# A change to a kernel

A Trainium2 kernel in Tile. Each change is traced through the code before it is run; then its result is given, and at the end why.

## The inputs

From the reference program:

~~~python
D_MODEL = 1024
BATCH = 1
SEQ = 256
DEPTH = 2
DEC_BATCH = 1
DEC_SEQ = 256
PAST_LEN = 128
N_MIXERS = 2
N_ATTN_LAYERS = (DEPTH + 1) // 2
N_CONV_LAYERS = DEPTH // 2
ATTN_HEAD_DIM = 128
ATTN_HEADS = D_MODEL // ATTN_HEAD_DIM
WINDOWS = (128, 512, 2048)
DILATIONS = (1, 4, 16)
N_GROUPS = len(WINDOWS)
QKV_COLS = N_GROUPS * 3 * ATTN_HEADS * ATTN_HEAD_DIM
ROPE_THETA = 500000.0
ROT_DIM = ATTN_HEAD_DIM // 4
NEG_INF = -1e30
CONV_WIDTH = 3
PEER_HEADS = 8
PEER_N_KEYS = 128
PEER_N_EXPERTS = PEER_N_KEYS * PEER_N_KEYS
PEER_QUERY_DIM = 256
PEER_HALF = PEER_QUERY_DIM // 2
PEER_TOPK = 16
PEER_CHUNK = 128
PLE_DIM = 256
DEEPNORM_ALPHA = (2.0 * DEPTH) ** 0.25
DEEPNORM_BETA = (8.0 * DEPTH) ** -0.25
LN_EPS = 1e-5
kernel_name = "hybrid_dilated_attn_shortconv_peer_encoder"
_drawn_inputs = setup_inputs
def setup_inputs(seed: int = 0) -> dict:
    key = jax.random.key(seed)
    ks = jax.random.split(key, 20)
    f32 = jnp.float32
    D = D_MODEL
    nrm = lambda k, shape, scale: jax.random.normal(k, shape, f32) * scale
    return {
        "x_prompt": nrm(ks[0], (BATCH, SEQ, D), 1.0),
        "x_sample": nrm(ks[1], (DEC_BATCH, DEC_SEQ, D), 1.0),
        "p_prompt": nrm(ks[2], (DEPTH, BATCH, SEQ, PLE_DIM), 1.0),
        "p_sample": nrm(ks[3], (DEPTH, DEC_BATCH, DEC_SEQ, PLE_DIM), 1.0),
        "attn_w_qkv": nrm(ks[4], (N_ATTN_LAYERS, D, QKV_COLS), D ** -0.5),
        "attn_w_out": nrm(ks[5], (N_ATTN_LAYERS, ATTN_HEADS * ATTN_HEAD_DIM, D), DEEPNORM_BETA * (ATTN_HEADS * ATTN_HEAD_DIM) ** -0.5),
        "conv_w_in": nrm(ks[6], (N_CONV_LAYERS, D, 3 * D), D ** -0.5),
        "conv_kernel": nrm(ks[7], (N_CONV_LAYERS, CONV_WIDTH, D), CONV_WIDTH ** -0.5),
        "conv_w_out": nrm(ks[8], (N_CONV_LAYERS, D, D), DEEPNORM_BETA * D ** -0.5),
        "peer_w_query": nrm(ks[9], (DEPTH, D, PEER_HEADS * PEER_QUERY_DIM), D ** -0.5),
        "peer_sub_keys": nrm(ks[10], (DEPTH, PEER_HEADS, 2, PEER_N_KEYS, PEER_HALF), PEER_HALF ** -0.5),
        "peer_u": nrm(ks[11], (DEPTH, PEER_N_EXPERTS, D), D ** -0.5),
        "peer_v": nrm(ks[12], (DEPTH, PEER_N_EXPERTS, D), DEEPNORM_BETA * PEER_HEADS ** -0.5),
        "ln1_gain": 1.0 + nrm(ks[13], (DEPTH, D), 0.01),
        "ln1_bias": nrm(ks[14], (DEPTH, D), 0.01),
        "ln2_gain": 1.0 + nrm(ks[15], (DEPTH, D), 0.01),
        "ln2_bias": nrm(ks[16], (DEPTH, D), 0.01),
        "ple_w_proj": nrm(ks[17], (DEPTH, PLE_DIM, D), PLE_DIM ** -0.5),
        "ple_w_gate": nrm(ks[18], (DEPTH, D, D), D ** -0.5),
    }
def setup_inputs(seed=0):
    import zlib
    import numpy as np
    out = dict(_drawn_inputs(seed))
    spreads = {}
    factors = {'ln1_gain': 3.403, 'ln1_bias': 3.407, 'ln2_gain': 3.801, 'ln2_bias': 4.009}
    for name, (base, spread) in spreads.items():
        noise = np.random.default_rng([zlib.crc32(name.encode()), seed]).standard_normal(out[name].shape)
        drawn = base * np.exp(spread * noise) if base else spread * noise
        out[name] = __import__('jax').numpy.asarray(drawn.astype(out[name].dtype))
    for name, factor in factors.items():
        out[name] = (out[name] * factor).astype(out[name].dtype)
    return out
~~~

## The kernel

This version passes the check below.

~~~python
import math
from contextlib import ExitStack
import concourse.bass as bass
import concourse.tile as tile
from concourse import mybir
from concourse._compat import with_exitstack
F32 = mybir.dt.float32
F8 = mybir.dt.float8e4
F16 = mybir.dt.float16
I32 = mybir.dt.int32
U32 = mybir.dt.uint32
AF = mybir.ActivationFunctionType
ALU = mybir.AluOpType
AX = mybir.AxisListType
P = 128
D = 1024
S = 256
NT = S // P
KC = D // P
H = 8
HD = 128
NG = 3
RH = 16
PH = 8
NK = 128
TOPK = 16
NSEL = PH * TOPK
ALPHA = 4.0 ** 0.25
EPS = 1e-5
SCALE = 1.0 / math.sqrt(HD)
RECTS = ((0, 1, 16), (1, 1, 8), (2, 2, 5), (4, 4, 3), (8, 8, 1))
NC_ = sum(na * n for _, na, n in RECTS)
WB = 1024
DEPTH = 2
CH = 16
TG = 16
GSC = 32768.0
ONE8 = 0x42600000
GB = 8
UR = 5
@with_exitstack
def encoder_trunk(ctx: ExitStack, tc: tile.TileContext, A: dict):
    nc = tc.nc
    ep = ctx.enter_context
    PS = bass.MemoryType.PSUM
    cp = ep(tc.tile_pool(name="const", bufs=1))
    stp = ep(tc.tile_pool(name="state", bufs=1))
    gp = ep(tc.tile_pool(name="gather", bufs=GB))
    kp = ep(tc.tile_pool(name="k2", bufs=6))
    pav = ep(tc.tile_pool(name="pav", bufs=2, space=PS))
    drp = ep(tc.tile_pool(name="drp", bufs=2, space=bass.MemoryType.DRAM))
    sp = ep(tc.tile_pool(name="small", bufs=2))
    n_ = [0]
    def T(pool, shape, tag, dt=F32, bufs=None):
        n_[0] += 1
        kw = {} if bufs is None else {"bufs": bufs}
        return pool.tile(shape, dt, name=f"{tag}_{n_[0]}", tag=tag, **kw)
    def k2(shape, pool=None):
        n = 1
        for v in shape:
            n *= v
        t = T(pool or kp, [P, 512], "k2")[:, :n]
        if len(shape) == 2:
            t = t.rearrange("p (a b) -> p a b", b=shape[1])
        return t
    ident = T(cp, [P, P], "ident")
    nc.scalar.dma_start(ident, A["ident"])
    iota = T(cp, [P, NC_], "iota")
    iota16 = T(cp, [P, CH, 2 * TG], "iota16", F16)
    iotaj = T(cp, [P, NK // 4], "iotaj", F16)
    def load_iotas():
        nc.scalar.dma_start(iota, A["iota"].broadcast_to([P, NC_]))
        nc.scalar.dma_start(iota16.rearrange("p a b -> p (a b)"), A["iota16"].broadcast_to([P, CH * 2 * TG]))
        nc.scalar.dma_start(iotaj, A["iotaj"].broadcast_to([P, NK // 4]))
    class Env:
        pass
    def wload(e, src, n=WB):
        raw = e.raw()[:, :n]
        nc.sync.dma_start(raw, src)
        return raw
    def mm(out, a, b, first, last):
        nc.tensor.matmul(out, a, b, start=first, stop=last)
    def wblocks(e, name, nb, cols=512):
        kpb = WB // cols
        src = A[name]
        for b in range(src.shape[1]):
            w = wload(e, src[nb, b])
            yield b * kpb, kpb, w.rearrange("p (c n) -> p c n", n=cols)
    def token_major_steps(e, xt, name, nb, ps, kcs=KC):
        ps += [e.mm() for _ in range(NT)]
        for c0, n, w in wblocks(e, name, nb):
            for t in range(NT):
                for c in range(n):
                    kc = c0 + c
                    mm(ps[t], xt[:, kc, t * P:(t + 1) * P], w[:, c], kc == 0, kc == kcs - 1)
            yield 2.5
    def token_major(e, xt, name, nb, kcs=KC):
        ps = []
        for _ in token_major_steps(e, xt, name, nb, ps, kcs):
            pass
        return ps
    def col_major(e, xt, name, cb):
        ps = e.mm()[:, :S]
        for c0, n, w in wblocks(e, name, cb, cols=P):
            for kc in range(KC):
                mm(ps, w[:, kc], xt[:, kc], kc == 0, kc == KC - 1)
        return ps
    def transpose_x(e, x, xt, natural=False):
        for t in range(NT):
            for half in range(2):
                pt = e.tr([4, P])
                for j in range(4):
                    kc = half * 4 + j
                    nc.tensor.transpose(pt[:, j], x[t][:, kc * P:(kc + 1) * P], ident)
                if not natural:
                    nc.scalar.activation(xt[:, half * 4:half * 4 + 4, t * P:(t + 1) * P], pt, AF.Copy)
                else:
                    for j in range(4):
                        o = xt[:, half * 4 + j].rearrange("p (q a b) -> p b a q", q=16, a=4, b=4)[:, 2 * t:2 * t + 2]
                        nc.scalar.activation(o, pt[:, j].rearrange("p (b a q) -> p b a q", b=2, a=4, q=16), AF.Copy)
        return xt
    def ln_params(e, which, i):
        g, b = e.ln(), e.ln()
        nc.scalar.dma_start(g, A[f"{which}_gain"][i:i + 1, :].broadcast_to([P, D]))
        nc.scalar.dma_start(b, A[f"{which}_bias"][i:i + 1, :].broadcast_to([P, D]))
        return g, b
    def layer_norm(xs, g, b):
        n = len(xs)
        mv = T(sp, [P, NT, 2], "lnmv")[:, :n]
        for t in range(n):
            st = T(sp, [P, 2, 6], "lnst")
            for c in range(2):
                nc.vector.bn_stats(st[:, c], xs[t][:, c * 512:(c + 1) * 512])
            nc.vector.bn_aggr(mv[:, t], st)
        ve, sd, r, a = (T(sp, [P, NT], f"ln{k}")[:, :n] for k in "vsra")
        nc.scalar.activation(ve, mv[:, :, 1], AF.Copy, bias=EPS)
        nc.scalar.activation(sd, ve, AF.Sqrt)
        nc.vector.reciprocal(r, sd)
        for t in range(n):
            q, v, w = (z[:, t:t + 1] for z in (r, ve, a))
            nc.scalar.activation(w, q, AF.Copy, scale=q)
            nc.scalar.activation(w, w, AF.Copy, scale=v)
            nc.scalar.activation(w, w, AF.Copy, scale=-0.5, bias=1.5)
            nc.scalar.activation(q, q, AF.Copy, scale=w)
        for t in range(n):
            x = xs[t]
            nc.vector.scalar_tensor_tensor(x, x, mv[:, t, 0:1], g, op0=ALU.subtract, op1=ALU.mult)
            nc.vector.scalar_tensor_tensor(x, x, r[:, t:t + 1], b, op0=ALU.mult, op1=ALU.add)
    def out_proj(e, x, ops, name, early=None):
        for nb in range(2):
            if nb == 0 and early:
                ps, steps = early
                for _ in steps:
                    pass
            else:
                ps = token_major(e, ops, name, nb)
            for t in range(NT):
                o = x[t][:, nb * 512:(nb + 1) * 512]
                nc.vector.scalar_tensor_tensor(o, o, ALPHA, ps[t], op0=ALU.mult, op1=ALU.add)
    def attention(e, g, x):
        ap = e.attn
        xt = e.xt()
        first = e.mask is None
        for kb in range(0, KC, 2):
            nc.scalar.dma_start(xt[:, kb:kb + 2].rearrange("p c s -> p (c s)"), A[f"xT{g}"][:, kb * S:(kb + 2) * S])
        if first:
            e.mask = T(ap, [P, NT, 512], "mask", bufs=1)
            e.rope = T(ap, [P, NT, 2, 2 * RH], "rope", bufs=1)
            nc.scalar.dma_start(e.rope, A["rope"])
        mask, rope = e.mask, e.rope
        ot = e.xt()
        done = {}
        def project(hp):
            base = (hp // 2) * 9 + (0 if hp % 2 == 0 else 5)
            qkT = T(ap, [P, NG, 4, S], "qkT", bufs=2)
            for gr in range(NG):
                ps = token_major(e, xt, "w_qkv", base + gr)
                for t in range(NT):
                    st = e.k2([4, HD])
                    nc.scalar.activation(st, ps[t].rearrange("p (a d) -> p a d", d=HD), AF.Copy)
                    c = rope[:, t, 0].unsqueeze(1).to_broadcast([P, 4, 2 * RH])
                    m1 = T(ap, [P, 4, 2 * RH], "rm1", bufs=2)
                    m2 = T(ap, [P, 4, 2 * RH], "rm2", bufs=2)
                    nc.gpsimd.tensor_tensor(m1, st[:, :, :2 * RH], c, op=ALU.mult)
                    for hf in range(2):
                        sn = rope[:, t, 1, hf * RH:(hf + 1) * RH].unsqueeze(1).to_broadcast([P, 4, RH])
                        nc.gpsimd.tensor_tensor(m2[:, :, hf * RH:(hf + 1) * RH], st[:, :, (1 - hf) * RH:(2 - hf) * RH], sn, op=ALU.mult)
                    nc.gpsimd.tensor_tensor(st[:, :, :2 * RH], m1, m2, op=ALU.add)
                    pt = e.tr([4, P])
                    for j in range(4):
                        nc.tensor.transpose(pt[:, j], st[:, j], ident)
                    nc.scalar.activation(qkT[:, gr, :, t * P:(t + 1) * P], pt, AF.Copy)
                yield 11
            v01 = T(ap, [P, NT, 2, 2, HD], "v01", bufs=2)
            ps = token_major(e, xt, "w_qkv", base + 3)
            for t in range(NT):
                nc.scalar.activation(v01[:, t].rearrange("p a b d -> p (a b d)"), ps[t], AF.Copy)
            yield 11
            if hp % 2 == 0:
                v2 = T(ap, [P, NT, 4, HD], "v2", bufs=2)
                ps = token_major(e, xt, "w_qkv", base + 4)
                for t in range(NT):
                    nc.scalar.activation(v2[:, t].rearrange("p a d -> p (a d)"), ps[t], AF.Copy)
                yield 11
            else:
                v2 = done[hp - 1][2]
            done[hp] = qkT, v01, v2
        def attend(hp):
            qkT, v01, v2 = done[hp]
            def scores(hh, t):
                sl = slice(t * P, (t + 1) * P)
                sc = e.sc([512])
                nc.tensor.matmul(sc[:, 0:256], qkT[:, 0, hh, sl], qkT[:, 0, 2 + hh], start=True, stop=True)
                nc.tensor.matmul(sc[:, 256:384], qkT[:, 1, hh, sl], qkT[:, 1, 2 + hh, sl], start=True, stop=True)
                nc.tensor.matmul(sc[:, 384:512], qkT[:, 2, hh, sl], qkT[:, 2, 2 + hh, sl], start=True, stop=True)
                pr = e.k2([4, P])
                prf = pr.rearrange("p a b -> p (a b)")
                nc.vector.scalar_tensor_tensor(prf, sc, SCALE, mask[:, t], op0=ALU.mult, op1=ALU.add)
                nm = T(sp, [P, 1], "nm")
                nc.vector.tensor_reduce(nm, prf, axis=AX.X, op=ALU.max, negate=True)
                den = T(sp, [P, 1], "den")
                nc.scalar.activation(prf, prf, AF.Exp, bias=nm, accum_out=den)
                rd = T(sp, [P, 1], "rd")
                nc.vector.reciprocal(rd, den)
                nc.scalar.activation(prf, prf, AF.Copy, scale=rd)
                return pr
            def values(hh, t, pr):
                h = hp * 2 + hh
                sl = slice(t * P, (t + 1) * P)
                pt = e.tr([4, P])
                for j in range(4):
                    nc.tensor.transpose(pt[:, j], pr[:, j], ident)
                pT = e.k2([4, P])
                nc.scalar.activation(pT, pt, AF.Copy)
                ov = e.sc([512])
                vs = (v01[:, 0, 0, hh], v01[:, 1, 0, hh], v01[:, t, 1, hh], v2[:, t, (hp % 2) * 2 + hh])
                for j in range(4):
                    nc.tensor.matmul(ov[:, :P], vs[j], pT[:, j], start=j == 0, stop=j == 3)
                nc.scalar.activation(ot[:, h, sl], ov[:, :P], AF.Copy)
            held = []
            for hh in range(2):
                for t in range(NT):
                    held.append((hh, t, scores(hh, t)))
                    if len(held) > AHEAD:
                        values(*held.pop(0))
                    yield 2.5
            for z in held:
                values(*z)
        yield from project(0)
        if first:
            nc.scalar.dma_start(mask, A["mask"])
            load_iotas()
        for t in range(NT):
            nc.scalar.dma_start(x[t], A[f"x{g}"][t])
        for hp in range(H // 2):
            if hp + 1 < H // 2:
                nxt = project(hp + 1)
                for cost in attend(hp):
                    yield cost
                    yield next(nxt, 0.0)
                yield from nxt
            else:
                ps = []
                steps = token_major_steps(e, ot, "w_out", 0, ps)
                for u, cost in enumerate(attend(hp)):
                    yield cost
                    if u < EARLY:
                        yield next(steps)
        out_proj(e, x, ot, "w_out", (ps, steps))
        yield 22
    def conv(e, x):
        xt = transpose_x(e, x, e.xt2(), natural=True)
        bounce = e.bounce
        if bounce:
            hd = T(drp, [P, KC, S], "hd")
        else:
            ht = e.xt()
        ck = T(sp, [P, KC, 3], "ck", bufs=1)
        nc.scalar.dma_start(ck, A["convk"])
        nat = lambda z: z.rearrange("p (q a b) -> p b a q", q=16, a=4, b=4)
        po = lambda z: z.rearrange("p (b a q) -> p b a q", q=16, a=4, b=4)
        for m in range(KC):
            ps = col_major(e, xt, "c_in", 3 * m)
            gc = k2([S])
            nc.scalar.activation(gc, ps, AF.Copy)
            ps = col_major(e, xt, "c_in", 3 * m + 1)
            hb = k2([S + 2])
            nc.gpsimd.memset(hb[:, 0:1], 0.0)
            nc.gpsimd.memset(hb[:, S + 1:S + 2], 0.0)
            nc.vector.tensor_mul(hb[:, 1:S + 1], gc, ps)
            cv = k2([S])
            nc.scalar.activation(cv, hb[:, 0:S], AF.Copy, scale=ck[:, m, 0:1])
            nc.vector.scalar_tensor_tensor(cv, hb[:, 1:S + 1], ck[:, m, 1:2], cv, op0=ALU.mult, op1=ALU.add)
            nc.vector.scalar_tensor_tensor(cv, hb[:, 2:S + 2], ck[:, m, 2:3], cv, op0=ALU.mult, op1=ALU.add)
            ps = col_major(e, xt, "c_in", 3 * m + 2)
            if bounce:
                hv = k2([S])
                nc.vector.tensor_mul(po(hv), nat(cv), nat(ps))
                nc.scalar.dma_start(hd[:, m], hv)
            else:
                nc.vector.tensor_mul(cv, cv, ps)
                nc.scalar.activation(po(ht[:, m]), nat(cv), AF.Copy)
            yield 10
        if bounce:
            ht = e.xt()
            for kb in range(0, KC, 4):
                nc.sync.dma_start(ht[:, kb:kb + 4], hd[:, kb:kb + 4])
        out_proj(e, x, ht, "c_out")
        yield 28
    def route(e, i, xt, need_t):
        kb = f"{int(need_t)}"
        eis = [[T(sp, [P, 2 * TOPK], f"ei{kb}{t}{nb}", I32, bufs=1) for nb in range(4)] for t in range(NT)] if not need_t else None
        efs = [T(sp, [P, NSEL], f"ef{kb}{t}", bufs=1) for t in range(NT)]
        gts = [T(sp, [P, PH, TOPK], f"gate{kb}{t}", bufs=1) for t in range(NT)]
        for nb in range(4):
            keys = k2([4, NK])
            nc.scalar.dma_start(keys, A[f"keys{i}"][nb])
            qT = [k2([2, S]) for _ in range(2)]
            for j in range(4):
                nc.scalar.activation(qT[j // 2][:, j % 2], col_major(e, xt, f"w_q{i}", 4 * nb + j), AF.Copy)
            for t in range(NT):
                pk = e.sc([4, NK])
                for j in range(4):
                    nc.tensor.matmul(pk[:, j], qT[j // 2][:, j % 2, t * P:(t + 1) * P], keys[:, j], start=True, stop=True)
                sc = k2([4, NK])
                nc.scalar.activation(sc, pk, AF.Copy)
                sv = T(sp, [P, 2, 2, TOPK], "sv")
                si = T(sp, [P, 2, 2, TOPK], "si", U32)
                for j in range(4):
                    s, v, x = sc[:, j], sv[:, j // 2, j % 2], si[:, j // 2, j % 2]
                    nc.vector.max(v[:, 0:8], s)
                    nc.vector.max_index(x[:, 0:8], v[:, 0:8], s)
                    nc.vector.match_replace(s, v[:, 0:8], s, -3.0e38)
                    nc.vector.max(v[:, 8:16], s)
                    nc.vector.max_index(x[:, 8:16], v[:, 8:16], s)
                sif = T(sp, [P, 2, 2, TOPK], "sif", bufs=SB)
                nc.scalar.activation(sif[:, :, 0], si[:, :, 0], AF.Copy, scale=float(NK))
                nc.scalar.activation(sif[:, :, 1], si[:, :, 1], AF.Copy)
                cand = T(sp, [P, 2, NC_], "cand")
                ci = T(sp, [P, 2, NC_], "ci", bufs=SB)
                for dst, src, eng in ((cand, sv, nc.vector), (ci, sif, nc.gpsimd)):
                    off = 0
                    for a0, na, n in RECTS:
                        for h in range(2) if na > 1 and n > 1 else (slice(0, 2),):
                            if na > 1 and n > 1:
                                eng.tensor_tensor(dst[:, h, off:off + na * n].rearrange("p (a b) -> p a b", b=n),
                                                  src[:, h, 1, 0:n].unsqueeze(1).to_broadcast([P, na, n]),
                                                  src[:, h, 0, a0:a0 + na].unsqueeze(2).to_broadcast([P, na, n]), op=ALU.add)
                            elif n > 1:
                                eng.tensor_tensor(dst[:, :, off:off + n], src[:, :, 1, 0:n], src[:, :, 0, a0:a0 + 1].to_broadcast([P, 2, n]), op=ALU.add)
                            else:
                                eng.tensor_tensor(dst[:, :, off:off + na], src[:, :, 0, a0:a0 + na], src[:, :, 1, 0:1].to_broadcast([P, 2, na]), op=ALU.add)
                        off += na * n
                fv = T(sp, [P, 2, TOPK], "fv")
                fi = T(sp, [P, 2, TOPK], "fi", U32)
                for h in range(2):
                    c = cand[:, h]
                    nc.vector.max(fv[:, h, 0:8], c)
                    nc.vector.max_index(fi[:, h, 0:8], fv[:, h, 0:8], c)
                    nc.vector.match_replace(c, fv[:, h, 0:8], c, -3.0e38)
                    nc.vector.max(fv[:, h, 8:16], c)
                    nc.vector.max_index(fi[:, h, 8:16], fv[:, h, 8:16], c)
                fif = T(sp, [P, 2, TOPK], "fif")
                nc.scalar.activation(fif, fi, AF.Copy)
                ef = efs[t][:, nb * 32:(nb + 1) * 32]
                for h in range(2):
                    for k in range(TOPK):
                        junk = T(sp, [P, NC_], "junk", bufs=2)
                        lk = nc.gpsimd if k >= LKP else nc.vector
                        lk.scalar_tensor_tensor(junk, iota, fif[:, h, k:k + 1], ci[:, h], op0=ALU.is_equal, op1=ALU.mult,
                                                       accum_out=ef[:, h * TOPK + k:h * TOPK + k + 1])
                if not need_t:
                    nc.vector.tensor_copy(eis[t][nb], ef)
                gt = gts[t][:, 2 * nb:2 * nb + 2]
                nf = T(sp, [P, 2], "nf")
                gs = T(sp, [P, 2], "gsum")
                nc.scalar.activation(nf, fv[:, :, 0], AF.Copy, scale=-1.0)
                for h in range(2):
                    nc.scalar.activation(gt[:, h], fv[:, h], AF.Exp, bias=nf[:, h:h + 1], accum_out=gs[:, h:h + 1])
                nc.vector.reciprocal(gs, gs)
                for h in range(2):
                    nc.scalar.activation(gt[:, h], gt[:, h], AF.Copy, scale=gs[:, h:h + 1])
                yield RCOST
        if not need_t:
            return eis, gts
        iT = T(stp, [P, NT, P], "iT", F16)
        jT = T(stp, [P, NT, P], "jT", F16)
        vT = T(stp, [P, NT, P], "vT")
        gT = T(stp, [P, 2, NT, P], "gT", F16)
        for t in range(NT):
            pk = k2([4, NSEL])
            ij = [pk[:, k].bitcast(I32) for k in range(3)]
            nc.vector.tensor_copy(ij[2], efs[t])
            nc.vector.tensor_scalar(ij[0], ij[2], 7, None, op0=ALU.logical_shift_right)
            nc.vector.tensor_scalar(ij[1], ij[2], 2, NK // 4 - 1, op0=ALU.logical_shift_right, op1=ALU.bitwise_and)
            nc.vector.tensor_scalar(ij[2], ij[2], 3, 26, op0=ALU.bitwise_and, op1=ALU.logical_shift_left)
            nc.vector.tensor_scalar(ij[2], ij[2], ONE8, None, op0=ALU.bitwise_or)
            pt = e.tr([4, P])
            for k in range(2):
                f = pk[:, 3] if k == 0 else efs[t]
                nc.vector.tensor_copy(f, ij[k])
                nc.tensor.transpose(pt[:, k], f, ident)
            nc.tensor.transpose(pt[:, 2], pk[:, 2], ident)
            nc.tensor.transpose(pt[:, 3], gts[t].rearrange("p a b -> p (a b)"), ident)
            nc.vector.tensor_copy(iT[:, t], pt[:, 0])
            nc.vector.tensor_copy(jT[:, t], pt[:, 1])
            nc.scalar.activation(vT[:, t], pt[:, 2], AF.Copy)
            nc.scalar.activation(gT[:, 0, t], pt[:, 3], AF.Copy, scale=GSC)
            nc.vector.scalar_tensor_tensor(gT[:, 1, t], pt[:, 3], GSC, gT[:, 0, t], op0=ALU.mult, op1=ALU.subtract)
        return [z.rearrange("p t c -> p (t c)") for z in (iT, jT, vT)] + [gT.rearrange("p q t c -> p q (t c)")]
    def gather(tab, idx):
        t = T(gp, [P, D], "g")
        nc.gpsimd.indirect_dma_start(out=t, out_offset=None, in_=tab, in_offset=bass.IndirectOffsetOnAxis(ap=idx, axis=0))
        return t
    def peer_gather(i, x, sel, done):
        u, v = A[f"u{i}"], A[f"v{i}"]
        eis, gts = sel
        def index(t, c):
            return eis[t][c // 32][:, c % 32:c % 32 + 1]
        def up(t, h):
            dots = T(sp, [P, TOPK], "dots", bufs=2)
            for k in range(TOPK):
                r = gather(u, index(t, h * TOPK + k))
                nc.vector.scalar_tensor_tensor(r, r, 1.0, x[t], op0=ALU.mult, op1=ALU.mult, accum_out=dots[:, k:k + 1])
                if k % 4 == 3:
                    yield GCOST
            cf = T(sp, [P, TOPK], "cf", bufs=2)
            nc.scalar.activation(cf, dots, AF.Gelu)
            nc.vector.tensor_mul(cf, cf, gts[t][:, h])
            cfs[t, h] = cf
        def down(t, h):
            cf = cfs.pop((t, h))
            if h == 0:
                acc[t] = T(stp, [P, D], "acc")
            for k in range(TOPK):
                r = gather(v, index(t, h * TOPK + k))
                c = cf[:, k:k + 1]
                if h == 0 and k == 0:
                    nc.vector.tensor_scalar(acc[t], r, c, None, op0=ALU.mult)
                else:
                    nc.vector.scalar_tensor_tensor(acc[t], r, c, acc[t], op0=ALU.mult, op1=ALU.add)
                if k % 4 == 3:
                    yield GCOST
            if h == PH - 1:
                nc.vector.scalar_tensor_tensor(x[t], x[t], ALPHA, acc[t], op0=ALU.mult, op1=ALU.add)
                done(t)
        cfs, acc = {}, {}
        yield 0.0
        steps = [(t, h) for t in range(NT) for h in range(PH)]
        yield from up(*steps[0])
        for n, step in enumerate(steps):
            if n + 1 < len(steps):
                yield from up(*steps[n + 1])
            yield from down(*step)
    def dense_u(e, i, xt, hid, b0):
        for b in range(2):
            w = wload(e, A[f"uT{i}"][b0 + b]).rearrange("p (c n) -> p c n", n=P)
            for kc in range(KC):
                mm(hid[:, b], w[:, kc], xt[:, kc], kc == 0, kc == KC - 1)
    def dense_pre(e, i, xt, pre):
        for p in range(NPRE):
            if p % 4 == 0:
                store = T(e.xp, [P, 4, 2, S], "x")
            hid = T(e.pout, [P, 512], "out").rearrange("p (a b) -> p a b", b=S)
            dense_u(e, i, xt, hid, 2 * p)
            nc.scalar.activation(store[:, p % 4], hid, AF.Gelu)
            pre.append(store[:, p % 4])
            yield 0.0
    def peer_dense(e, i, xt, sel, spill, newx, pre):
        dp = e.dense
        iT, jT, vT, gT = sel
        out = [[T(e.pout, [P, 512], "out") for _ in range(2)] for _ in range(NT)]
        nblk = NK
        pend = None
        def down(hid, G, pr, b0):
            if hid is None:
                hs = pre[b0 // 2]
            else:
                hs = T(dp, [P, 2, S], "hs", bufs=2)
                nc.scalar.activation(hs, hid, AF.Gelu)
            nc.vector.scalar_tensor_tensor(hs, hs, 1.0 / GSC, G[:, 2 * pr:2 * pr + 2], op0=ALU.mult, op1=ALU.mult)
            for b in range(2):
                blk = b0 + b
                w = wload(e, A[f"v{i}"][blk * P:(blk + 1) * P, :])
                for t in range(NT):
                    for n in range(2):
                        mm(out[t][n], hs[:, b, t * P:(t + 1) * P], w[:, n * 512:(n + 1) * 512], blk == 0, blk == nblk - 1)
        Jw = T(dp, [P, S, NK // 4], "J", I32, bufs=1)
        for tg in range(S // TG // 2):
            ts = slice(tg * 2 * TG, (tg + 1) * 2 * TG)
            bc = [P, 2 * TG, NK // 4]
            eq = T(dp, [P, 2 * CH * 2 * TG], "I0", F16, bufs=2).rearrange("p (a b) -> p a b", b=NK // 4)
            nc.vector.tensor_tensor(eq, iotaj.unsqueeze(1).to_broadcast(bc), jT[:, ts].unsqueeze(2).to_broadcast(bc), op=ALU.is_equal)
            nc.vector.tensor_tensor(Jw[:, ts], eq, vT[:, ts].unsqueeze(2).to_broadcast(bc), op=ALU.mult)
        J = Jw.rearrange("p a b -> p (a b)").bitcast(F8).rearrange("p (a b) -> p a b", b=NK)
        yield 30
        def scatter(c):
            G = T(dp, [P, CH, S], "G", bufs=2)
            ic = T(dp, [P, S], "ic", F16, bufs=1)
            nc.vector.tensor_scalar(ic, iT, float(-c * CH), None, op0=ALU.add)
            for tg in range(S // TG):
                ts = slice(tg * TG, (tg + 1) * TG)
                if tg % 2 == 0:
                    t2 = slice(tg * TG, (tg + 2) * TG)
                    I1 = T(dp, [P, CH, 2 * TG], "I1", F16, bufs=1)
                    I0w = T(dp, [P, 2 * CH * 2 * TG], "I0", F16, bufs=2).rearrange("p (q a b) -> p q a b", q=2, a=CH)
                    nc.vector.tensor_tensor(I1, iota16, ic[:, t2].unsqueeze(1).to_broadcast([P, CH, 2 * TG]), op=ALU.is_equal)
                    bc = [P, 2, CH, 2 * TG]
                    nc.vector.tensor_tensor(I0w, I1.unsqueeze(1).to_broadcast(bc), gT[:, :, t2].unsqueeze(2).to_broadcast(bc), op=ALU.mult)
                I0 = I0w[:, :, :, (tg % 2) * TG:(tg % 2 + 1) * TG]
                ps = T(e.phid, [P, 512], "hid").rearrange("p (a q b) -> p a q b", q=2, b=CH)
                gv = G[:, :, ts]
                if c < SCU:
                    for k in range(TG):
                        for q in range(2):
                            nc.tensor.matmul(ps[:, k, 0], J[:, tg * TG + k], I0[:, q, :, k], start=q == 0, stop=q == 1)
                    nc.scalar.activation(gv, ps[:, :, 0].rearrange("p a b -> p b a"), AF.Copy)
                    yield G
                    continue
                for k in range(TG):
                    nc.tensor.matmul(ps[:, k], J[:, tg * TG + k], I0[:, :, :, k], start=True, stop=True)
                nc.scalar.activation(gv, ps[:, :, 0].rearrange("p a b -> p b a"), AF.Copy)
                nc.vector.tensor_tensor(gv, gv, ps[:, :, 1].rearrange("p a b -> p b a"), op=ALU.add)
                yield G
        G = None
        for G in scatter(0):
            pass
        yield 15
        for c in range(nblk // CH):
            nxt = scatter(c + 1) if c + 1 < nblk // CH else iter(())
            Gn = None
            for pr in range(CH // 2):
                b0 = c * CH + 2 * pr
                if len(pre) > b0 // 2:
                    hid = None
                else:
                    hid = T(e.phid, [P, 512], "hid").rearrange("p (a b) -> p a b", b=S)
                    dense_u(e, i, xt, hid, b0)
                if pend:
                    down(*pend)
                pend = (hid, G, pr, b0)
                Gn = next(nxt, Gn)
                Gn = next(nxt, Gn)
                yield 13
            G = Gn
        down(*pend)
        x = newx()
        for t in range(NT):
            nc.sync.dma_start(x[t], spill[t])
            for n in range(2):
                o = x[t][:, n * 512:(n + 1) * 512]
                nc.vector.scalar_tensor_tensor(o, o, ALPHA, out[t][n], op0=ALU.mult, op1=ALU.add)
        return x
    def ple(e, g, i, x, which):
        pt = e.pt()
        nc.sync.dma_start(pt, A[f"pT{g}"][i].rearrange("p (c s) -> p c s", s=S))
        project = lambda nb: token_major(e, pt, f"w_p{i}", nb, kcs=2)
        pp = project(0) if e.deep else None
        if which:
            norms(e, which, i, x)
        xt = transpose_x(e, x, e.xt())
        for nb in range(2):
            if nb:
                pp = project(nb) if e.deep else None
            ps = token_major(e, xt, f"w_g{i}", nb)
            sg = []
            for t in range(NT):
                s = k2([512])
                nc.scalar.activation(s, ps[t], AF.Sigmoid)
                sg.append(s)
            pp = pp or project(nb)
            for t in range(NT):
                o = x[t][:, nb * 512:(nb + 1) * 512]
                nc.vector.tensor_mul(sg[t], sg[t], pp[t])
                nc.vector.tensor_add(o, o, sg[t])
                if i == DEPTH - 1:
                    nc.sync.dma_start(A[f"out{g}"][t][:, nb * 512:(nb + 1) * 512], o)
            yield 15
    def norms(e, which, i, x):
        gb = ln_params(e, which, i)
        layer_norm(x, *gb)
    def finish(e, g, i, x, norm=True):
        yield from ple(e, g, i, x, "ln2" if norm else None)
    p1 = ExitStack()
    p2 = ExitStack()
    def newbx():
        return T(stp, [P, KC, S], "bx1T")
    env = {}
    SCU = 1
    NPRE = 8
    AHEAD = 1
    EARLY = 0
    PFIRST = True
    LKP = 16
    SB = 2
    R1 = 8
    KAB = 4
    def ring(pool, shape, tag, dt=F32, bufs=None):
        return lambda: T(pool, shape, tag, dt, bufs)
    def psring(pool, tag):
        def f(shape):
            n = 1
            for v in shape:
                n *= v
            z = T(pool, [P, 512], tag)[:, :n]
            return z.rearrange("p (a b) -> p a b", b=shape[1]) if len(shape) == 2 else z
        return f
    def open1():
        e = Env()
        e.mask = None
        e.attn = p1.enter_context(tc.tile_pool(name="attn", bufs=2))
        w = p1.enter_context(tc.tile_pool(name="w1", bufs=R1))
        xp = p1.enter_context(tc.tile_pool(name="xt1", bufs=2))
        pm = p1.enter_context(tc.tile_pool(name="pm1", bufs=3, space=PS))
        ptr = p1.enter_context(tc.tile_pool(name="pt1", bufs=3, space=PS))
        e.raw = e.ln = ring(w, [P, WB], "raw")
        e.xt = ring(xp, [P, KC, S], "x")
        e.mm, e.tr, e.sc = ring(pm, [P, 512], "mm"), psring(ptr, "tr"), psring(ptr, "tr")
        ka = p1.enter_context(tc.tile_pool(name="k2a", bufs=KAB))
        e.k2 = lambda shape: k2(shape, ka)
        env[1] = e
    def open2():
        p1.close()
        w = p2.enter_context(tc.tile_pool(name="w2", bufs=4))
        xp = p2.enter_context(tc.tile_pool(name="xt2", bufs=2))
        dp = p2.enter_context(tc.tile_pool(name="dense", bufs=2))
        po = p2.enter_context(tc.tile_pool(name="po2", bufs=4, space=PS))
        ph = p2.enter_context(tc.tile_pool(name="ph2", bufs=2, space=PS))
        a = Env()
        a.bounce = True
        a.deep = False
        a.pt = lambda: k2([2, S])
        a.raw = a.ln = ring(w, [P, WB], "raw")
        a.xt = a.xt2 = ring(xp, [P, KC, S], "x")
        a.mm, a.tr, a.sc = ring(pav, [P, 512], "av"), psring(pav, "av"), psring(pav, "av")
        b = Env()
        b.bounce = False
        b.deep = PFIRST
        b.pt = lambda: T(dp, [P, 2, S], "hs", bufs=2)
        b.mm, b.tr, b.sc = ring(po, [P, 512], "out"), psring(ph, "hid"), psring(ph, "hid")
        b.dense, b.pout, b.phid, b.xp = dp, po, ph, xp
        b.raw = b.ln = ring(dp, [P, WB], "ur", bufs=UR)
        b.xt = ring(xp, [P, KC, S], "x")
        b.xt2 = ring(dp, [P, KC, S], "G")
        env["a"], env["b"] = a, b
    GCOST = 6.0
    T0B = 280.0
    RCOST = 21.0
    PM = -10000.0
    PRT = -12000.0
    PF = -8000.0
    PB = -8000.0
    PD = -10000.0
    PG = 0.0
    pri = [PM, PB]
    def thread_a():
        x = [T(stp, [P, D], f"xa{t}") for t in range(NT)]
        e = env[1]
        for i in range(DEPTH):
            pri[0] = PM
            if i == 0:
                yield from attention(e, 0, x)
            else:
                e = env["a"]
                yield from conv(e, x)
            norms(e, "ln1", i, x)
            pri[0] = PRT
            yield 0.0
            xt = transpose_x(e, x, newbx() if i == 0 else e.xt())
            sel = yield from route(e, i, xt, False)
            pri[0] = PG
            gb = [None]
            def done(t):
                if gb[0] is None:
                    gb[0] = ln_params(env["a"], "ln2", i)
                layer_norm([x[t]], *gb[0])
            yield from peer_gather(i, x, sel, done)
            pri[0] = PM
            yield from finish(env["a"], 0, i, x, False)
    def thread_b():
        def newx():
            z = T(env["b"].dense, [P, CH, S], "G", bufs=2).rearrange("p a b -> p (a b)")
            return [z[:, t * D:(t + 1) * D] for t in range(NT)]
        for i in range(DEPTH):
            pri[1] = PB
            if i == 0:
                e = r = env[1]
                x = [T(e.attn, [P, D], f"y{t}", bufs=1) for t in range(NT)]
                yield from attention(e, 1, x)
            else:
                e = r = env["b"]
                yield from conv(e, x)
            norms(e, "ln1", i, x)
            spill = T(drp, [NT, P, D], "spill")
            bxt = transpose_x(e, x, newbx())
            for t in range(NT):
                nc.sync.dma_start(spill[t], x[t])
            if i == 0:
                open2()
                r = env["b"]
            pre = []
            pg = dense_pre(env["b"], i, bxt, pre)
            rg = route(r, i, bxt, True)
            while True:
                try:
                    cost = next(rg)
                except StopIteration as z:
                    sel = z.value
                    break
                next(pg, None)
                yield cost
            e = env["b"]
            for _ in pg:
                yield 6.0
            pri[1] = PD
            x = yield from peer_dense(e, i, bxt, sel, spill, newx, pre)
            pri[1] = PF
            yield 0.0
            yield from finish(e, 1, i, x)
    open1()
    th = [[0.0, thread_a(), 0], [T0B, thread_b(), 1]]
    while th:
        cur = min(th, key=lambda z: z[0])
        tc.cur_priority = int((cur[0] + pri[cur[2]]) * 1000)
        try:
            cur[0] += next(cur[1])
        except StopIteration:
            th.remove(cur)
    p2.close()
def _tok_order():
    import numpy as np
    t = np.arange(S)
    return np.argsort((t % 4) * 64 + ((t // 4) % 4) * 16 + t // 16, kind="stable")
def _layout(inputs):
    import numpy as np
    order = _tok_order()
    inv = {k: np.asarray(v) for k, v in inputs.items()}
    out = {}
    def wblk(w, n=512):
        k, m = w.shape
        kpb = WB // n
        return w.reshape(k // (P * kpb), kpb, P, m // n, n).transpose(3, 0, 2, 1, 4).reshape(m // n, k // (P * kpb), P, WB)
    def put(name, a):
        out[name] = np.ascontiguousarray(a)
    for g, nm in enumerate(("prompt", "sample")):
        x = inv[f"x_{nm}"][0][order]
        put(f"x{g}", x.reshape(NT, P, D))
        put(f"xT{g}", x.T.reshape(KC, P, S).transpose(1, 0, 2).reshape(P, KC * S))
        p = inv[f"p_{nm}"][:, 0][:, order]
        put(f"pT{g}", p.transpose(0, 2, 1).reshape(DEPTH, 2, P, S).transpose(0, 2, 1, 3).reshape(DEPTH, P, 2 * S))
    w = inv["attn_w_qkv"][0].reshape(D, NG, 3, H, HD)
    cols = []
    for qd in range(2):
        for hp in range(2):
            h0 = qd * 4 + hp * 2
            for gr in range(NG):
                cols += [w[:, gr, 0, h0:h0 + 2], w[:, gr, 1, h0:h0 + 2]]
            cols += [w[:, 0, 2, h0:h0 + 2], w[:, 1, 2, h0:h0 + 2]]
            if hp == 0:
                cols += [w[:, 2, 2, qd * 4:qd * 4 + 4]]
    put("w_qkv", wblk(np.concatenate([c.reshape(D, -1) for c in cols], axis=1)))
    put("w_out", wblk(inv["attn_w_out"][0]))
    wi = inv["conv_w_in"][0].reshape(D, 3, KC, P)
    put("c_in", wblk(wi[:, [1, 2, 0]].transpose(0, 2, 1, 3).reshape(D, 3 * D), P))
    put("c_out", wblk(inv["conv_w_out"][0]))
    put("convk", inv["conv_kernel"][0].T.reshape(KC, P, 3).transpose(1, 0, 2))
    for i in range(DEPTH):
        put(f"w_q{i}", wblk(inv["peer_w_query"][i], P))
        put(f"w_g{i}", wblk(inv["ple_w_gate"][i]))
        put(f"w_p{i}", wblk(inv["ple_w_proj"][i]))
        put(f"keys{i}", inv["peer_sub_keys"][i].reshape(4, 4, NK, P).transpose(0, 3, 1, 2))
        put(f"u{i}", inv["peer_u"][i])
        put(f"uT{i}", inv["peer_u"][i].reshape(NK, P, KC, P).transpose(0, 3, 2, 1).reshape(NK, P, D))
        put(f"v{i}", inv["peer_v"][i])
    for n in ("ln1_gain", "ln1_bias", "ln2_gain", "ln2_bias"):
        put(n, inv[n])
    put("ident", np.eye(P, dtype=np.float32))
    put("iota16", np.repeat(np.arange(CH, dtype=np.float16), 2 * TG)[None])
    put("iotaj", np.arange(NK // 4, dtype=np.float16)[None])
    put("iota", np.arange(NC_, dtype=np.float32)[None])
    t = order
    m = np.full((NT, P, 512), -1e30, dtype=np.float32)
    d = np.abs(t[:, None] - t[None, :])
    for j in range(NT):
        q = slice(j * P, (j + 1) * P)
        m[j, :, 0:256][d[q] <= 64] = 0.0
        m[j, :, 256:384][(d[q, q] % 4 == 0) & (d[q, q] <= 256)] = 0.0
        m[j, :, 384:512][d[q, q] % 16 == 0] = 0.0
    put("mask", m.transpose(1, 0, 2))
    inv_freq = (500000.0 ** (-(np.arange(0, 2 * RH, 2) / (2.0 * RH)))).astype(np.float32)
    ang = t.astype(np.float32)[:, None] * inv_freq[None]
    c, s = np.cos(ang), np.sin(ang)
    put("rope", np.stack([np.concatenate([c, c], 1), np.concatenate([-s, s], 1)], 1).astype(np.float32).reshape(NT, P, 2, 2 * RH).transpose(1, 0, 2, 3))
    return out
def kernel(**inputs):
    import numpy as np
    import concourse.bacc as _bacc
    from concourse.bass_utils import run_bass_kernel_spmd
    arrays = _layout(inputs)
    nc = _bacc.Bacc("TRN2", target_bir_lowering=False, num_devices=1)
    A, feed = {}, {}
    for name, a in arrays.items():
        feed[f"in_{name}_dram"] = a
        A[name] = nc.dram_tensor(f"in_{name}_dram", a.shape, mybir.dt.from_np(a.dtype), kind="ExternalInput").ap()
    for g in range(2):
        A[f"out{g}"] = nc.dram_tensor(f"out_{g}_dram", (NT, P, D), F32, kind="ExternalOutput").ap()
    with tile.TileContext(nc, schedule_with_timeline_sim=True) as tc:
        encoder_trunk(tc, A)
    r = run_bass_kernel_spmd(nc, [feed], core_ids=[0])
    inv_order = np.argsort(_tok_order())
    return tuple(r.results[0][f"out_{g}_dram"].reshape(S, D)[inv_order][None] for g in range(2))
~~~

## The check

Each version is built for the chip and then run in the instruction-level simulator with its race detector on. The run must end, and the outputs must be finite and agree with the reference within bounds. A version can fail by a data race, a semaphore race, a deadlock, NaN or inf, wrong values, a read of memory that it has not written, or a refusal by the build. The simulator fills memory that was never written with NaN and refuses most reads of bytes that still belong to an earlier tile. Tile gives a tile its slot at its first write; tiles of one tag take their slots in the order in which the code first writes them, while other ready work may be reordered; a deadlock over slots is found when the kernel is built.

## Change 1, to the kernel above

~~~diff
--- before.py
+++ after.py
@@ -307,6 +307,17 @@
                 nc.sync.dma_start(ht[:, kb:kb + 4], hd[:, kb:kb + 4])
         out_proj(e, x, ht, "c_out")
         yield 28
+    def top16(rows):
+        for s, v, x in rows:
+            nc.vector.max(v[:, 0:8], s)
+        for s, v, x in rows:
+            nc.vector.max_index(x[:, 0:8], v[:, 0:8], s)
+        for s, v, x in rows:
+            nc.vector.match_replace(s, v[:, 0:8], s, -3.0e38)
+        for s, v, x in rows:
+            nc.vector.max(v[:, 8:16], s)
+        for s, v, x in rows:
+            nc.vector.max_index(x[:, 8:16], v[:, 8:16], s)
     def route(e, i, xt, need_t):
         kb = f"{int(need_t)}"
         eis = [[T(sp, [P, 2 * TOPK], f"ei{kb}{t}{nb}", I32, bufs=1) for nb in range(4)] for t in range(NT)] if not need_t else None
@@ -326,13 +337,7 @@
                 nc.scalar.activation(sc, pk, AF.Copy)
                 sv = T(sp, [P, 2, 2, TOPK], "sv")
                 si = T(sp, [P, 2, 2, TOPK], "si", U32)
-                for j in range(4):
-                    s, v, x = sc[:, j], sv[:, j // 2, j % 2], si[:, j // 2, j % 2]
-                    nc.vector.max(v[:, 0:8], s)
-                    nc.vector.max_index(x[:, 0:8], v[:, 0:8], s)
-                    nc.vector.match_replace(s, v[:, 0:8], s, -3.0e38)
-                    nc.vector.max(v[:, 8:16], s)
-                    nc.vector.max_index(x[:, 8:16], v[:, 8:16], s)
+                top16([(sc[:, j], sv[:, j // 2, j % 2], si[:, j // 2, j % 2]) for j in range(4)])
                 sif = T(sp, [P, 2, 2, TOPK], "sif", bufs=SB)
                 nc.scalar.activation(sif[:, :, 0], si[:, :, 0], AF.Copy, scale=float(NK))
                 nc.scalar.activation(sif[:, :, 1], si[:, :, 1], AF.Copy)
@@ -353,22 +358,19 @@
                         off += na * n
                 fv = T(sp, [P, 2, TOPK], "fv")
                 fi = T(sp, [P, 2, TOPK], "fi", U32)
-                for h in range(2):
-                    c = cand[:, h]
-                    nc.vector.max(fv[:, h, 0:8], c)
-                    nc.vector.max_index(fi[:, h, 0:8], fv[:, h, 0:8], c)
-                    nc.vector.match_replace(c, fv[:, h, 0:8], c, -3.0e38)
-                    nc.vector.max(fv[:, h, 8:16], c)
-                    nc.vector.max_index(fi[:, h, 8:16], fv[:, h, 8:16], c)
+                top16([(cand[:, h], fv[:, h], fi[:, h]) for h in range(2)])
                 fif = T(sp, [P, 2, TOPK], "fif")
                 nc.scalar.activation(fif, fi, AF.Copy)
                 ef = efs[t][:, nb * 32:(nb + 1) * 32]
-                for h in range(2):
-                    for k in range(TOPK):
-                        junk = T(sp, [P, NC_], "junk", bufs=2)
-                        lk = nc.gpsimd if k >= LKP else nc.vector
-                        lk.scalar_tensor_tensor(junk, iota, fif[:, h, k:k + 1], ci[:, h], op0=ALU.is_equal, op1=ALU.mult,
-                                                       accum_out=ef[:, h * TOPK + k:h * TOPK + k + 1])
+                hit = [k2([LKN, NC_]) for _ in range(2 * TOPK // LKN)]
+                bc = [P, LKN, NC_]
+                parts = [(z, n * LKN // TOPK, n * LKN % TOPK) for n, z in enumerate(hit)]
+                for z, h, k in parts:
+                    nc.vector.tensor_tensor(z, iota.unsqueeze(1).to_broadcast(bc), fif[:, h, k:k + LKN].unsqueeze(2).to_broadcast(bc), op=ALU.is_equal)
+                for z, h, k in parts:
+                    nc.vector.tensor_tensor(z, z, ci[:, h].unsqueeze(1).to_broadcast(bc), op=ALU.mult)
+                for z, h, k in parts:
+                    nc.vector.tensor_reduce(ef[:, h * TOPK + k:h * TOPK + k + LKN], z, axis=AX.X, op=ALU.add)
                 if not need_t:
                     nc.vector.tensor_copy(eis[t][nb], ef)
                 gt = gts[t][:, 2 * nb:2 * nb + 2]
@@ -591,7 +593,7 @@
     AHEAD = 1
     EARLY = 0
     PFIRST = True
-    LKP = 16
+    LKN = 8
     SB = 2
     R1 = 8
     KAB = 4
@@ -644,29 +646,36 @@
         b.xt2 = ring(dp, [P, KC, S], "G")
         env["a"], env["b"] = a, b
     GCOST = 6.0
-    T0B = 280.0
+    T0A = 280.0
     RCOST = 21.0
     PM = -10000.0
-    PRT = -12000.0
+    PA = -6000.0
+    PRT = -9000.0
     PF = -8000.0
     PB = -8000.0
     PD = -10000.0
     PG = 0.0
     pri = [PM, PB]
+    met = []
     def thread_a():
         x = [T(stp, [P, D], f"xa{t}") for t in range(NT)]
-        e = env[1]
         for i in range(DEPTH):
-            pri[0] = PM
             if i == 0:
-                yield from attention(e, 0, x)
+                pri[0] = PA
+                yield 0.0
+                yield from attention(env[1], 0, x)
+                norms(env[1], "ln1", i, x)
+                met.append(0)
+                while "a" not in env:
+                    yield 1.0
+                e = env["a"]
             else:
-                e = env["a"]
+                pri[0] = PM
                 yield from conv(e, x)
-            norms(e, "ln1", i, x)
+                norms(e, "ln1", i, x)
             pri[0] = PRT
             yield 0.0
-            xt = transpose_x(e, x, newbx() if i == 0 else e.xt())
+            xt = transpose_x(e, x, e.xt())
             sel = yield from route(e, i, xt, False)
             pri[0] = PG
             gb = [None]
@@ -695,21 +704,25 @@
             bxt = transpose_x(e, x, newbx())
             for t in range(NT):
                 nc.sync.dma_start(spill[t], x[t])
+            pre = []
             if i == 0:
+                sel = yield from route(r, i, bxt, True)
+                while not met:
+                    yield 1.0
                 open2()
-                r = env["b"]
-            pre = []
-            pg = dense_pre(env["b"], i, bxt, pre)
-            rg = route(r, i, bxt, True)
-            while True:
-                try:
-                    cost = next(rg)
-                except StopIteration as z:
-                    sel = z.value
-                    break
-                next(pg, None)
-                yield cost
-            e = env["b"]
+                e = env["b"]
+                pg = dense_pre(e, i, bxt, pre)
+            else:
+                pg = dense_pre(e, i, bxt, pre)
+                rg = route(r, i, bxt, True)
+                while True:
+                    try:
+                        cost = next(rg)
+                    except StopIteration as z:
+                        sel = z.value
+                        break
+                    next(pg, None)
+                    yield cost
             for _ in pg:
                 yield 6.0
             pri[1] = PD
@@ -718,7 +731,7 @@
             yield 0.0
             yield from finish(e, 1, i, x)
     open1()
-    th = [[0.0, thread_a(), 0], [T0B, thread_b(), 1]]
+    th = [[T0A, thread_a(), 0], [0.0, thread_b(), 1]]
     while th:
         cur = min(th, key=lambda z: z[0])
         tc.cur_priority = int((cur[0] + pri[cur[2]]) * 1000)
~~~

### Trace

1. Hunks in order.
- New helper `top16(rows)`: the max, max_index, match_replace, max, max_index sequence, issued row by row within each stage.
- `route`: two loops become `top16` calls on `sc`/`sv`/`si` and on `cand`/`fv`/`fi`.
- `route`: the `junk` lookup becomes four `hit` tiles of tag k2 in `kp` (6 slots), then is_equal, mult and reduce into `ef`.
- `LKP` becomes `LKN = 8`; `T0B` becomes `T0A`; `PA`, `met` and a new `PRT` appear.
- `thread_a`: layer 0 attention and ln1 use `env[1]`, then a handshake follows, and the route runs in `env["a"]` with `xt` from `e.xt()` instead of `newbx()`.
- `thread_b`: the layer 0 route is finished in `env[1]`, then comes a wait on `met`, `open2()` and `dense_pre`. Layer 1 stays interleaved.
- Start times: b at 0, a at 280.

2. Does `top16` keep each row's order? For j=0, `max` gives v[0:8], `max_index` reads the unmodified `s`, `match_replace` alters `s`, then the second pair runs on it. Stages interleave rows only: rows are disjoint slices `sc[:, j]`, `sv[:, j // 2, j % 2]`, or `cand[:, h]`. The last row is the same. `v` and `x` have 16 columns, all written. Values are unchanged.

3. Are the lookup's shapes right? NC_ = 16+8+10+12+8 = 54, and 8*54 = 432 fits in 512. `2 * TOPK // LKN` = 4 tiles. `parts` gives (h,k) = (0,0), (0,8), (1,0), (1,8). The output slices are columns 0:8, 8:16, 16:24 and 24:32 of `ef`, so all 32 are written. Each row of z has one match, since `fi` indexes 0..53. The sum is that `ci` value plus 53 zeros, exact in fp32. Everything is F32 in SBUF from partition 0, so the quadrants agree. The Trainium skill's VectorE page has reduction along the free dimension on this engine. The mult writes z in place element for element, at the same addresses.

4. Who writes `iota` first? b now enters attention first, finds `e.mask is None`, and after `project(0)` (yields 5*11 = 55) issues the mask load and `load_iotas()`. a starts at 280 and sees the mask tile already made. b's attention is 198+40+22 = 260, so its route starts after the iota loads. The tile and its writers precede every reader in the code.

5. Do four `hit` tiles overfill k2? At t=0 `keys` and two `qT` are held for t=1's `pk` matmuls. `sc` is the fourth, hit0 and hit1 make six. `sc` is free once `top16` and its readers finish, so hit2 takes that slot. hit3 makes a seventh live tile in code order.

What can free one? The mult and reduce on hit0 do not read hit3, so they are ready while hit3 waits. Independently, `pk` for t=1 needs only `qT`, `keys` and a PSUM slot, and it frees three. Neither needs hit3, so there is no cycle. At t=1, `keys` and `qT` are finished with after `pk`, leaving `sc` plus four, five of six. The margin is thin, but ready work may pass the blocked write.

6. Does the layer 0 route of b collide with a's attention? a's attention uses `ka` for k2 through `e.k2`, so `kp` belongs to b alone there. Shared are `raw` (8), `mm` (3) and `tr` (3). b's `pk` leaves to `sc`, whose slot depends on b's own vector work. a's tiles leave to `k2a` and `qkT`, none of which wait on b's `kp`. No loop of waits forms.

7. Does the handshake end, and are closed pools still used? a reaches 280+260 = 540, runs `norms(env[1], ...)`, appends to `met` and yields 1. b, at 428 after eight RCOST yields, polls by 1.0 up to 540, sees `met` and opens the second set. a at 541 finds `env["a"]`. All of a's uses of `env[1]` are already issued, and its `xa` tiles lie in `state`. b's `y` tiles were spilled before `open2()`. `r` is `env[1]` for the whole layer 0 route. The names resolve: `e` is `env["b"]` in layer 0 after open2 and at layer 1's start.

8. Ring "x" of xt2 has two slots. b writes store0 at 540; a's `xt` comes at 541; store1 comes at p=4, time 564. store1 must wait for a's `xt`, last read by the query projections. a's route uses w2, pav, kp and sp, none held by b then: b's route is over. The stuck hids p4 to p7 fill the four "out" banks and only hold b back. When a's route ends, store1 gets its slot. Store0 need not free first, so it closes.

9. Layer 1 has the routes side by side. b: 540+48+30+15+832 = 1465, ple to 1495, conv to 1603, route from 1603. a: 541+168+768 = 1477, ple to 1507, conv to 1615, route from 1615.

The x order is b's ple `xt`, a's ple `xt`, b's `ht`, a's conv `xt`, a's `ht`, store0 (1603), a's route `xt` (1615), store1 (1687). Each before store1 finds a finished predecessor. store1 waits for a's last projections (code time 1741). Meanwhile p4 and p5 occupy two of four "out" banks, and b's nb=3 projections run through the other two. p6 and p7 come after those. a's projections leave through pav, so a does not need the stuck banks.

10. Then k2 with both routes: at 1615 b holds three, a takes three, and a's `sc` needs a seventh. b's `pk` for t=1 needs a "hid" bank (two; pk0 left into an earlier `sc`), so it can run early and free b's three. Then a's `sc` and hits proceed as in step 5, with a's next `pk` in "av". The next pairs, 1624/1636 and 1645/1657, repeat it: what holds a slot is always released by work that needs no later k2 slot. In the conv phase nothing of k2 crosses a yield; ple's `pt` alone does. Fits.

11. Are the other single-slot tags safe? `bx1T` is now used by b only, one layer after another. `ef0`, `gate0` and `ei0` belong to a, and layer 1's first writes come after the gather. `ci` and `sif` (2 slots) live within one step. Space shrinks by `junk`; pool sizes stay the same.

12. Weighing: values and operands close. The riskiest new access is hit3's first write in a full k2 ring, closed by `nc.vector.tensor_reduce(...)` on hit0 and by the t=1 `pk` matmul, both free of hit3. Next is store1 behind a's `xt`. A slot deadlock at build is the remaining danger; the forecast is a pass.

Verdict before the run: it passes the check (chance of passing: 77 in 100).

### Result

The version deadlocked.

~~~text
DeadlockException: Deadlock detected!
Tile ck_2440_13091 (needed by I-13092, InstDMACopy from kernel.py::279) is waiting for a slot of tag 'ck' of pool 'small' (bufs=1); all of that tag's slots are held by ck_2415_12961.
Tile av_2463_13197 (needed by I-13200, InstMatmult from kernel.py::82) is waiting for a slot of tag 'av' of pool 'pav' (bufs=2); all of that tag's slots are held by av_2448_13125, av_2460_13184.
Tile raw_2487_13308 (needed by I-13309, InstDMACopy from kernel.py::79) is waiting for a slot of tag 'raw' of pool 'w2' (bufs=4); all of that tag's slots are held by raw_2464_13198, raw_2468_13217, raw_2480_13276, raw_2483_13289.
Tile out_2473_13243 (needed by I-13246, InstMatmult from kernel.py::82) is waiting for a slot of tag 'out' of pool 'po2' (bufs=4); all of that tag's slots are held by out_2451_13139, out_2454_13152, out_2458_13171, out_2470_13230.
Tile ur_2509_13413 (needed by I-13414, InstDMACopy from kernel.py::79) is waiting for a slot of tag 'ur' of pool 'dense' (bufs=5); all of that tag's slots are held by ur_2474_13244, ur_2478_13263, ur_2490_13322, ur_2493_13335, ur_2497_13354.
If the tiles on a line above must be live at the same time, raise bufs= for their tag or give some of them another tag.
  line 820, in kernel: with tile.TileContext(nc, schedule_with_timeline_sim=True) as tc:
~~~

## Trying a fix

`ck_2440` waits for `ck_2415`, the one slot of `ck` in `small`. Step 9 puts the convs at 1495 and 1507; step 11 passes over `ck`. Counting tiles, `ck_2415` is b's; two blocks of 9 and a's 6 tiles lead to a's `ck_2440`. Without it a's `cv` (2447) cannot be written. By the order rule b's next k2 tile, `gc` (2453), must follow it, so `out_2451` is never read and b's conv never releases `ck`. The `av`, `raw`, `out` and `ur` lines are the jam behind. The new start times and handshake set this off by overlapping the convs. A repair can give each conv its own coefficients; a second slot keeps the overlap. No other single-slot tag is written by both threads at once.

~~~diff
--- before.py
+++ after.py
@@ -276,5 +276,5 @@
         else:
             ht = e.xt()
-        ck = T(sp, [P, KC, 3], "ck", bufs=1)
+        ck = T(sp, [P, KC, 3], "ck", bufs=2)
         nc.scalar.dma_start(ck, A["convk"])
         nat = lambda z: z.rearrange("p (q a b) -> p b a q", q=16, a=4, b=4)
~~~

Only two convs exist, so neither waits for a `ck` slot; a's `cv` is written and the k2 order moves on. The slot costs 96 bytes per partition, while the removed `junk` gave back 448. Conv blocks need at most four k2 tiles and end within one step. The remaining risk is what the deadlock hid: the side-by-side layer 1 routes in six k2 slots and `store` behind a's `xt`. Both appear to drain, so a pass is likelier. Chance of passing: 77 in 100.

The patched version passed the check.

The pass confirms that a second `ck` slot removes the deadlock and that the feared layer 1 waits drain; the patched version was not run on a chip. The patch cures the fault: each convolution holds its own coefficients. It gives up no overlap and no part of the change, only 96 bytes per partition. A `ck` tag named per thread would serve as well, or start times that keep the convolutions apart.

## Why change 1 failed

The rule is the check's own: tiles of one tag are first written in code order. So a write that lacks its data stops every later tile of that tag, even one that another thread needs before it can free what the first write waits for. Free slots in the ring do not help.

Before the change the start times protected the line: the whole of thread a's convolution stood in code before thread b's began, so the single `ck` slot passed from one to the other without a circle.

On a chip. The build stops while the instructions are being ordered, so no program exists and nothing reaches a chip.

The trace in hindsight. Step 11 went wrong. It asked about single-slot tags and listed `bx1T`, `ef0`, `gate0` and `ei0`, but not `"ck", bufs=1`, which both threads use. Step 9 had already given the evidence: conv of b from 1495 to 1603 and of a from 1507 to 1615.

Step 10 then passed the phase with "In the conv phase nothing of k2 crosses a yield". That is true of the code order, but it assumed each trip could finish, and trip 0 of a cannot without its `ck`.

In the earlier kernel, with `T0B = 280.0`, a's conv runs from 1226 to 1334 and b's from about 1615. Moving thread a's start from 0.0 to `T0A` and thread b's from 280 to 0.0, and adding the handshake, removed that distance.

Step 12 named a slot deadlock as the remaining danger, but placed it at hit3 and store1. No line of the message names them, and the patched version passes with both left as they were.

To carry over. When a change moves the start times of interleaved threads, list every tag that both threads use and recompute whether their uses now overlap with more tiles live than the tag has slots. Where they do, check whether a first write that depends on the waiting tile, in a tag the threads share, stands in code order before first writes of that tag that the holder needs to finish.
